# Hybrid transformer stack with three attention branches, gated merge, FFN and SSD

A Trainium2 kernel in Tile, and a series of changes to it. Each change is traced through the code, then its result is given.

Two `First` layers run three attention branches over 512 latent and 256 context tokens, merge them with tanh gates, and end in a convolutional feed-forward; the `Second` part runs SSD and sparse attention on the latent tokens. TensorE works on float32r high and low halves that `split` makes with ScalarE and VectorE, and `mm3` sums three products per weight tile in PSUM. Weights pass through `WS` streams, whose raw tiles take the two `wr` slots and whose converted halves take three `wh` and three `wl` slots. While attention runs, `fill` slips in gate projections, spilled to DRAM in `self.th`, and `ada` chunks that write two columns of `self.mod` each. Tiles share slots by tag, and a slot passes to the next tile of its tag only after the last access to the earlier one.

## The inputs

The reference program's inputs, by name, type and shape:

~~~text
x: float32 [1, 512, 1024]
c: float32 [1, 1024]
ctx: float32 [1, 256, 1024]
c_ctx: float32 [1024]
w_ada: float32 [2, 1024, 6144]
b_ada: float32 [2, 6144]
g_norm1: float32 [2, 1024]
w_in: float32 [2, 1024, 2720]
lam: float32 [2, 4, 64]
g_diff: float32 [2, 128]
g_cq: float32 [2, 256]
w_uq: float32 [2, 256, 768]
g_ckv: float32 [2, 128]
w_ukv: float32 [2, 128, 1024]
sink: float32 [2, 8]
w_branch: float32 [2, 3, 512, 1024]
w_gate: float32 [2, 1024, 3072]
b_gate: float32 [2, 3072]
w_o: float32 [2, 1024, 1024]
g_norm2: float32 [2, 1024]
w_up: float32 [2, 1024, 5632]
conv_w: float32 [2, 3, 5632]
conv_b: float32 [2, 5632]
w_down: float32 [2, 2816, 1024]
g_final: float32 [1024]
attn_norm_w_2: float32 [2, 1024]
w_in_2: float32 [2, 1024, 2964]
ssd_conv_w_2: float32 [2, 4, 1024]
ssd_conv_b_2: float32 [2, 1024]
ssd_dt_bias_2: float32 [2, 8]
ssd_a_log_2: float32 [2, 8]
ssd_d_2: float32 [2, 8]
ssd_norm_w_2: float32 [2, 512]
sc_conv_w_2: float32 [2, 3, 256]
cmp_k_pos_2: float32 [2, 32, 64]
cmp_k_w1_2: float32 [2, 2048, 128]
cmp_k_w2_2: float32 [2, 128, 64]
cmp_v_pos_2: float32 [2, 32, 64]
cmp_v_w1_2: float32 [2, 2048, 128]
cmp_v_w2_2: float32 [2, 128, 64]
w_out_2: float32 [2, 1024, 1024]
ffn_norm_w_2: float32 [2, 1024]
ffn_w_up_2: float32 [2, 1024, 5504]
ffn_conv_w_2: float32 [2, 3, 5504]
ffn_conv_b_2: float32 [2, 5504]
ffn_w_down_2: float32 [2, 2752, 1024]
final_norm_w_2: float32 [1024]
~~~

## The kernel

This version passes the check below. Parts that the changes do not touch are left out, as marked.

~~~python
import math
from contextlib import ExitStack, contextmanager
import numpy as np
import concourse.bass as bass
import concourse.tile as tile
from concourse import mybir
F32 = mybir.dt.float32
F32R = mybir.dt.float32r
BF16 = mybir.dt.bfloat16
AF = mybir.ActivationFunctionType
OP = mybir.AluOpType
AX = mybir.AxisListType
PSUM = bass.MemoryType.PSUM
P = 128
D = 1024
KD = D // P
S = 512
C = 256
T = S + C
EPS = 1e-6
NEG = -1e30
D_FF = 2816
D_FF_2 = 2752
ALL = ["pM", "pT", "po", "pT"]
LAT = (0, S)
CTX = (S, C)
class Gen:
    def __init__(self, tc, ins, outs, ctx, dbg=None):
        self.tc, self.nc, self.I, self.O, self.ctx = tc, tc.nc, ins, outs, ctx
        self.dbg = dbg
        self.n = 0
        self.nd = 0
        self.banks = ["pM"]
        self.cp = ctx.enter_context(tc.tile_pool(name="cp", bufs=1))
        self.ps = ctx.enter_context(tc.tile_pool(name="ps", bufs=1, space=PSUM))
        self.dram = ctx.enter_context(tc.tile_pool(name="dram", bufs=1, space=bass.MemoryType.DRAM))
        self.pbufs = dict(pS=2, pT=2, po=1, pM=1)
    @contextmanager
    def pool(self, W, **bufs):
        with self.tc.tile_pool(name=self.nm("wp"), bufs=1) as sb:
            self.sb, self.W, self.bufs = sb, W, bufs
            yield
    def nm(self, p):
        self.n += 1
        return f"{p}_{self.n}"
    def const(self, shape, dt=F32, name="c"):
        name = self.nm(name)
        return self.cp.tile(shape, dt, name=name, tag=name, bufs=1)
    def param(self, shape, dt=F32, name="c"):
        n = int(np.prod(shape[1:]))
        tag, b = ("K128", 24) if n <= 32 else ("K512", 6)
        assert n <= 128
        return self.cp.tile(shape, dt, name=self.nm(name), tag=tag, bufs=b)
    def t(self, tag, shape, dt=F32, name=None):
        return self.sb.tile(shape, dt, name=self.nm(name or tag), tag=tag, bufs=self.bufs[tag])
    def slot(self, tag, name="s", dt=F32):
        return self.t(tag, [P, self.W], dt, name)
    def slotr(self, tag, name="r"):
        return self.slot(tag, name, F32R)
    def small(self, w=8, name="m"):
        return self.cp.tile([P, 8], F32, name=self.nm(name), tag="sm", bufs=34)[:, :w]
    def row(self, name):
        return self.cp.tile([P, 32], F32, name=self.nm(name), tag="row", bufs=4)
    def scratch(self, w=P, name="scr"):
        return self.cp.tile([P, 256], F32, name=self.nm(name), tag="scr", bufs=2)[:, :w]
    def bank(self, tag):
        w = 1024 if tag == "pS" else 512
        return self.ps.tile([P, w], F32, name=self.nm(tag), tag=tag, bufs=self.pbufs[tag])
    def dump(self, name, aps):
        if self.dbg is None or name not in self.dbg:
            return
        dst = self.dbg[name]
        for i, ap in enumerate(aps):
            self.nc.sync.dma_start(dst[i * P:i * P + ap.shape[0], :ap.shape[-1]], ap)
    def act(self, out, in_, func=AF.Copy, **kw):
        return self.nc.scalar.activation(out, in_, func, **kw)
    def tt(self, out, a, b, op):
        return self.nc.vector.tensor_tensor(out, a, b, op=op)
    def stt(self, out, a, s, b, op0, op1):
        return self.nc.vector.scalar_tensor_tensor(out, a, s, b, op0=op0, op1=op1)
    def ptt(self, out, a, b, op):
        return self.nc.gpsimd.tensor_tensor(out, a, b, op=op)
    def mm(self, out, l, r, start, stop):
        return self.nc.tensor.matmul(out, l, r, start=start, stop=stop)
    def tr(self, out, in_):
        k = in_.shape[0]
        return self.nc.tensor.transpose(out, in_, self.ident[:k, :k])
    def split(self, hi, lo, src):
        self.act(hi, src)
        self.tt(lo, src, hi.bitcast(F32), OP.subtract)
    def mm3(self, ps, w, x):
        n = len(w)
        for i in range(n):
            (wh, wl), (xh, xl) = w[i], x[i]
            self.mm(ps, wh, xh, i == 0, False)
            self.mm(ps, wh, xl, False, False)
            self.mm(ps, wl, xh, False, i == n - 1)
# ... lines 98 to 119 left out
    def rope_tables(self, n):
        out = []
        for i in n:
            x = self.cp.tile([P, S], F32, name=self.nm("rt"), tag="rope", bufs=4)
            self.nc.sync.dma_start(x, self.I["k_rope"][i])
            out.append(x)
        return out
    def columns(self, parts, name):
# ... lines 128 to 132 left out
        for x in parts:
            k = x.shape[0]
            nc.sync.dma_start(rows[r:r + k, :x.shape[-1]], x)
            r += k
        ps = self.bank("po")
        self.tr(ps[:, :r], rows[:r, :P])
        c = self.param([P, r], name=name)
        nc.vector.tensor_copy(c, ps[:, :r])
        return c
    def wstream(self, w, r0, KT, c0, c1, cc=256, tc=128):
        return WS(self, w, r0, KT, c0, c1, cc, tc)
    def stats(self, sq, Dn, ntt, eps=EPS):
        ps = self.bank("po")
        st, rs = self.row("st"), self.row("rs")
        for tt in range(ntt):
            self.mm(ps[:, tt:tt + 1], sq[:, tt * P:(tt + 1) * P], self.ones, True, True)
        self.nc.vector.tensor_scalar(st[:, :ntt], ps[:, :ntt], 1.0 / Dn, eps, op0=OP.mult, op1=OP.add)
        self.ptt(rs[:, :ntt], st[:, :ntt], self.half[:, :ntt], OP.pow)
        return rs
    def rep(self, rs, c0, ntt):
        ps = self.bank("pS")
        for tt in range(ntt):
            c = c0 + tt
            self.mm(ps[:, tt * P:(tt + 1) * P], rs[:, c:c + 1].to_broadcast([P, P]), self.ident, True, True)
        return ps
# ... lines 158 to 188 left out
    def dense(self, wp, x, seg, M=P):
        o, w = seg
        self.nd += 1
        ps = self.bank(self.banks[self.nd % len(self.banks)])
        self.mm3(ps[:M, :w], wp, [(h[:h.shape[0], o:o + w], l[:l.shape[0], o:o + w]) for h, l in x])
        return ps[:M, :w]
    def dense_raw(self, wp, x, segs, M=P, r0=0, tag="R"):
        out = self.slot(tag, "dr")
        for sg in segs:
            ps = self.dense(wp, x, sg, M)
            self.act(out[r0:r0 + M, sg[0]:sg[0] + sg[1]], ps)
        return out
    def spill1(self, x, n, r0=0, r1=P):
        d = self.dram.tile([P, n], F32, name=self.nm("spill"), bufs=1)
        self.nc.sync.dma_start(d[r0:r1], x[r0:r1, :n])
        return d
    def load1(self, d, n, r0=0, r1=P):
        x = self.slot("L", "ld")
        self.nc.sync.dma_start(x[r0:r1, :n], d[r0:r1])
        return x
    def spill(self, h, n):
        return [self.spill1(x, n) for x in h]
    def load_tokens(self):
# ... lines 212 to 214 left out
        for half in range(2):
# ... lines 216 to 220 left out
            for k in range(4):
                ps = self.bank("pS")
                for j, r in enumerate(raws):
                    self.tr(ps[:, j * P:(j + 1) * P], r[:, k * P:(k + 1) * P])
# ... lines 225 to 228 left out
    def cond(self):
# ... lines 230 to 232 left out
        nc.sync.dma_start(rows[8:16, :P], self.I["c_ctx"].rearrange("(k p) -> k p", p=P))
        ps = self.bank("po")
        self.tr(ps[:, :16], rows[:16, :P])
        t = self.const([P, 16], name="cth")
# ... lines 237 to 244 left out
        self.tt(self.cst[:, :, 2:4], sv, self.cst[:, :, 0:2].bitcast(F32), OP.subtract)
    def ada(self, l, r0, r1, mod, bada):
        nc = self.nc
        w = self.I["w_ada"][l].rearrange("(k p) n -> p k n", p=P)
        for c in range(r0 * P, r1 * P, 256):
            raw = self.t("wr", [P, KD, 256], F32, "aw")
            nc.sync.dma_start(raw, w[:, :, c:c + 256])
            ps = self.bank("pM")
            for k in range(2):
                hi = self.t("wh", [P, 4, 256], F32R, "ah")
                lo = self.t("wl", [P, 4, 256], F32R, "al")
                self.split(hi, lo, raw[:, 4 * k:4 * k + 4])
                for j in range(4):
                    kt = 4 * k + j
                    self.mm(ps[:4, :256], self.cst[:, kt], hi[:, j], kt == 0, False)
                    self.mm(ps[:4, :256], self.cst[:, kt], lo[:, j], False, kt == 7)
            row = self.scratch(256, "mrow")[:4]
            self.act(row, ps[:4, :256])
            p2 = self.bank("pM")
            r = c // P
            for j in range(2):
                self.mm(p2[:, 2 * j:2 * j + 2], row[:, j * P:(j + 1) * P], self.sel, True, True)
            for v in range(2):
                self.tt(mod[:, v, r:r + 2], p2[:, :4].rearrange("p (j v) -> p v j", v=2)[:, v], bada[:, r:r + 2], OP.add)
class WS:
    def __init__(self, g, w, r0, rows, c0, c1, cc, tc):
        self.g, self.w, self.r0 = g, w, r0
        self.rows = [P] * rows if isinstance(rows, int) else rows
        self.c1, self.cc, self.tc = c1, cc, tc
        self.raw = self.cur = None
        self.rawr = self.curr = (0, 0)
# ... lines 276 to 301 left out
def rope(g, x, cos, sin, r0, r1, half):
    nc = g.nc
    sw = g.slot("R", "sw")
    for b in range(r0, r1, 2 * half):
        nc.sync.dma_start(sw[b:b + half, :S], x[b + half:b + 2 * half, :S])
        nc.sync.dma_start(sw[b + half:b + 2 * half, :S], x[b:b + half, :S])
    g.ptt(sw[r0:r1, :S], sw[r0:r1, :S], sin[r0:r1], OP.mult)
    g.ptt(x[r0:r1, :S], x[r0:r1, :S], cos[r0:r1], OP.mult)
    g.tt(x[r0:r1, :S], x[r0:r1, :S], sw[r0:r1, :S], OP.add)
def q_stacks(g, x, n):
    out = []
    for m in range(2):
        r = slice(64 * m, 64 * m + 64)
        o = slice(64 - 64 * m, 128 - 64 * m)
        q = g.slotr("K", "qs")
        g.act(q[r, :n], x[r, :n])
        g.tt(q[o, :n], x[r, :n], q[r, :n].bitcast(F32), OP.subtract)
        out.append(q)
    return out
def k_stacks(g, x, n, maps=(0, 1), tag="K"):
    nc = g.nc
    out = []
    for m in maps:
        r = slice(64 * m, 64 * m + 64)
        o = slice(64 - 64 * m, 128 - 64 * m)
        kh, kl = g.slotr(tag, "kh"), g.slotr(tag, "kl")
        g.act(kh[r, :n], x[r, :n])
        g.tt(kl[r, :n], x[r, :n], kh[r, :n].bitcast(F32), OP.subtract)
        nc.gpsimd.dma_start(kh[o, :n], kh[r, :n])
        nc.gpsimd.dma_start(kl[o, :n], kl[r, :n])
        out.append((kh, kl))
    return out
def v_tokens(g, x, n, pack=None, tag="K"):
    nt = n // P
    if pack is None:
        vh, vl = g.slotr(tag, "vh"), g.slotr(tag, "vl")
        packs = None
    else:
        packs = [g.slotr(tag, "vp") for _ in pack]
    for t0 in range(0, nt, 4):
        k = min(4, nt - t0)
        ps = g.bank("pT")
        for j in range(k):
            g.tr(ps[:, j * P:(j + 1) * P], x[:, (t0 + j) * P:(t0 + j + 1) * P])
        if pack is None:
            s = slice(t0 * P, (t0 + k) * P)
            g.split(vh[:, s], vl[:, s], ps[:, :k * P])
        else:
            pv = ps[:, :k * P].rearrange("p (t d) -> p t d", d=P)
            for vp, c in zip(packs, pack):
                v3 = vp.rearrange("p (t d) -> p t d", d=P)[:, t0:t0 + k]
                g.act(v3[:, :, 0:64], pv[:, :, c:c + 64])
                g.tt(v3[:, :, 64:128], pv[:, :, c:c + 64], v3[:, :, 0:64].bitcast(F32), OP.subtract)
    if pack is None:
        return [(vh[:, t * P:(t + 1) * P], vl[:, t * P:(t + 1) * P]) for t in range(nt)]
    return [[vp[:, t * P:(t + 1) * P] for t in range(nt)] for vp in packs]
def softmax_tile(g, ps, c0, c1, scale, pt, nb, sm, nsink=None):
    nc = g.nc
    mx = g.small(1, "mx")
    nc.vector.reduce_max(mx, ps[:, c0:c1], axis=AX.X)
    if nsink is None:
        nc.vector.tensor_scalar(nb, mx, -scale, None, op0=OP.mult)
    else:
        nc.vector.tensor_scalar(nb, mx, -scale, nsink, op0=OP.mult, op1=OP.min)
    g.act(pt[:, c0:c1], ps[:, c0:c1], AF.Exp, scale=scale, bias=nb, accum_out=sm)
def pv(g, jobs, ps, packed):
    units = []
    cur, used = [], 0
    for job in jobs:
        v, srcs, off = job
        n = len(srcs) * P
        if used + n > 512:
            units.append(cur)
            cur, used = [], 0
        cur.append((v, srcs, off, used))
        used += n
    units.append(cur)
    nj, ji = len(jobs), 0
    for u in units:
        pt = g.bank("pT")
        n = sum(len(x[1]) for x in u) * P
        for v, srcs, off, o in u:
            for j, s in enumerate(srcs):
                g.tr(pt[:s.shape[-1], o + j * P:o + (j + 1) * P], s)
        kk = u[0][1][0].shape[-1]
        hi = g.t("ph", [P, 512], F32R, "ph")
        lo = g.t("pl", [P, 512], F32R, "pl")
        g.split(hi[:kk, :n], lo[:kk, :n], pt[:kk, :n])
        for v, srcs, off, o in u:
            w = len(srcs) * P
            out = ps[:, off:off + w]
            h, l = hi[:kk, o:o + w], lo[:kk, o:o + w]
            first, last = ji == 0, ji == nj - 1
            if packed:
                g.mm(out, v, h, first, False)
                g.mm(out, v, l, False, last)
            else:
                g.mm(out, v[0], h, first, False)
                g.mm(out, v[0], l, False, False)
                g.mm(out, v[1], h, False, last)
            ji += 1
def unpack_heads(g, ps, y, r, o, w):
    d = y[r:r + 64, o:o + w]
    g.act(d, ps[64:128, :w])
    g.tt(d, ps[0:64, :w], d, OP.add)
class First:
    def __init__(self, g, l, h, ada_next=None):
        self.g, self.l, self.h = g, l, h
        self.ctxq = l == 0
        self.segs = [LAT, CTX]
        self.qsegs = [LAT, CTX] if self.ctxq else [LAT]
        self.nq = T if self.ctxq else S
# ... lines 414 to 450 left out
    def mods(self, which):
        g = self.g
        o = 0 if which == 1 else 24
        A, B = [], []
# ... lines 455 to 460 left out
        return A, B
    def ada(self, r0, r1):
        self.g.ada(self.l, r0, r1, self.mod, self.bada)
    def win(self, c0, c1, cc=256):
        return self.g.wstream(self.g.I["w_in"][self.l], 0, KD, c0, c1, cc)
    def branch_a(self):
        g, l, nc = self.g, self.l, self.g.nc
        u = self.u
        sc = 64 ** -0.5
        wq, wk, wv = self.win(0, 512, P), self.win(512, 1024, P), self.win(1024, 1536, P)
        out = []
        for h in range(4):
            q = g.dense_raw(wq.get(h * P, P), u, self.qsegs)
            rope(g, q, g.cos64, g.sin64, 0, P, 32)
            qs = q_stacks(g, q, self.nq)
            k = g.dense_raw(wk.get(512 + h * P, P), u, self.segs)
            rope(g, k, g.cos64, g.sin64, 0, P, 32)
            ks = k_stacks(g, k, T)
            v = g.dense_raw(wv.get(1024 + h * P, P), u, self.segs)
            vt = v_tokens(g, v, T)
            y = g.slot("P", "ya")
            groups = [([0, 1], True), ([2, 3], True)] + ([([4, 5], False)] if self.ctxq else [])
            for qts, lat in groups:
                c0 = 0 if lat else S
                ws = []
                for qt in qts:
                    sm = g.small(2, "sm")
                    pp = []
                    for m in range(2):
                        ps = g.bank("pS")
                        qa = qs[m][:, qt * P:(qt + 1) * P]
                        kh, kl = ks[m]
                        for o, w in ([LAT] if lat else []) + [CTX]:
                            g.mm(ps[:, o:o + w], qa, kh[:, o:o + w], True, False)
                            g.mm(ps[:, o:o + w], qa, kl[:, o:o + w], False, True)
                        p = g.slot("P", "p")
                        nb = g.small(1, "nb")
                        softmax_tile(g, ps, c0, T, sc, p, nb, sm[:, m:m + 1])
                        pp.append(p)
                    r = g.small(2, "r")
                    nc.vector.reciprocal(r, sm)
                    nc.gpsimd.tensor_scalar(pp[1][:, c0:], pp[1][:, c0:], r[:, 1:2], self.nlam, op0=OP.mult, op1=OP.mult)
                    g.stt(pp[0][:, c0:], pp[0][:, c0:], r[:, 0:1], pp[1][:, c0:], OP.mult, OP.add)
                    ws.append(pp[0])
                po = g.bank("po")
                kts = range(6) if lat else range(4, 6)
                jobs = [(vt[kt], [w[:, kt * P:(kt + 1) * P] for w in ws], 0) for kt in kts]
                pv(g, jobs, po, False)
                g.act(y[:, qts[0] * P:qts[0] * P + 256], po[:, :256])
            sq = g.slot("P", "sq")
            g.act(sq[:, :self.nq], y[:, :self.nq], AF.Square)
            ntt = self.nq // P
            rp = g.rep(g.stats(sq, P, ntt), 0, ntt)
            g.stt(y[:, :self.nq], y[:, :self.nq], self.gd, rp[:, :self.nq], OP.mult, OP.mult)
            g.dump(f"ya{l}_{h}", [y[:, :self.nq]])
            out.append(g.spill1(y, self.nq))
        return out
    def branch_b(self):
        g, l, nc, I = self.g, self.l, self.g.nc, self.g.I
        u, nq = self.u, self.nq
        sc = 96 ** -0.5
        w = self.win(1536, 1952)
        cq = [g.dense_raw(w.get(1536 + j * P, P), u, self.qsegs) for j in range(2)]
        rq = g.stats(g.sumsq(cq, nq), 256, nq // P)
        rp = g.rep(rq, 0, nq // P)
        qn = []
        for j in range(2):
            hl = (g.slotr("K", "cqh"), g.slotr("K", "cql"))
            g.stt(cq[j][:, :nq], cq[j][:, :nq], self.gcq[:, j:j + 1], rp[:, :nq], OP.mult, OP.mult)
            g.split(hl[0][:, :nq], hl[1][:, :nq], cq[j][:, :nq])
            qn.append(hl)
        ckv = g.dense_raw(w.get(1792, P), u, self.segs)
        rk = g.stats(g.sumsq([ckv], T), P, T // P)
        rp = g.rep(rk, 0, T // P)
        kvn = (g.slotr("K", "kvh"), g.slotr("K", "kvl"))
        g.stt(ckv, ckv, self.gckv, rp[:, :T], OP.mult, OP.mult)
        g.split(kvn[0], kvn[1], ckv)
        kr = g.dense_raw(w.get(1920, 32), u, self.segs, 32, r0=64)
        rope(g, kr, g.cosb, g.sinb, 64, 96, 16)
        krx = g.slotr("K", "krx")
        g.split(krx[64:96], krx[96:128], kr[64:96])
        self.projections()
        wuq = g.wstream(I["w_uq"][l], 0, 2, 0, 768, 384, 384)
        wkv = g.wstream(I["w_ukv"][l], 0, 1, 0, 1024, 1024, 1024)
        out = []
        def pro(h):
            q = g.dense_raw(wuq.get(h * 96, 96), qn, self.qsegs, 96)
            rope(g, q, g.cosb, g.sinb, 64, 96, 16)
            qh, ql = g.slotr("K", "qh"), g.slotr("K", "ql")
            g.split(qh[:96, :nq], ql[:96, :nq], q[:96, :nq])
            kv = g.dense_raw(wkv.get(h * P, P), [kvn], self.segs)
            kh, kl = g.slotr("K", "kh"), g.slotr("K", "kl")
            g.split(kh[:64], kl[:64], kv[:64])
            nc.gpsimd.dma_start(kh[64:96], krx[64:96])
            nc.gpsimd.dma_start(kl[64:96], krx[96:128])
            vp = v_tokens(g, kv, T, [64])[0]
            return qh, ql, kh, kl, vp
        st = pro(0)
        for h in range(8):
            if h % 2 == 0:
                y = g.slot("P", "yb")
            qh, ql, kh, kl, vp = st
            groups = [([0, 1], True), ([2, 3], True)] + ([([4, 5], False)] if self.ctxq else [])
            for qts, lat in groups:
                c0 = 0 if lat else S
                ws = []
                for qt in qts:
                    ps = g.bank("pS")
                    cs = slice(qt * P, (qt + 1) * P)
                    for o, w in ([LAT] if lat else []) + [CTX]:
                        g.mm(ps[:, o:o + w], qh[:96, cs], kh[:96, o:o + w], True, False)
                        g.mm(ps[:, o:o + w], qh[:96, cs], kl[:96, o:o + w], False, False)
                        g.mm(ps[:, o:o + w], ql[:96, cs], kh[:96, o:o + w], False, True)
                    p, nb, sm = g.slot("P", "p"), g.small(1, "nb"), g.small(2, "sm")
                    softmax_tile(g, ps, c0, T, sc, p, nb, sm[:, 0:1])
                    nc.vector.reciprocal(sm[:, 1:2], sm[:, 0:1])
                    nc.gpsimd.tensor_scalar(p[:, c0:], p[:, c0:], sm[:, 1:2], 1.0, op0=OP.mult, op1=OP.mult)
                    ws.append(p)
                po = g.bank("po")
                kts = range(6) if lat else range(4, 6)
                pv(g, [(vp[kt], [w[:, kt * P:(kt + 1) * P] for w in ws], 0) for kt in kts], po, True)
                unpack_heads(g, po, y, 64 * (h % 2), qts[0] * P, len(qts) * P)
            if h < 7:
                st = pro(h + 1)
            self.fill(h)
            if h % 2:
                g.dump(f"yb{l}_{h // 2}", [y[:, :nq]])
                out.append(g.spill1(y, nq))
        return out
    def branch_c(self):
        g, l, nc, I = self.g, self.l, self.g.nc, self.g.I
        u, nq = self.u, self.nq
        sc = 64 ** -0.5
        k = g.load1(self.pk, T)
        rope(g, k, g.cos64, g.sin64, 0, P, 32)
        ks = k_stacks(g, k, T, tag="K")
        v = g.load1(self.pv, T)
        vps = v_tokens(g, v, T, [0, 64], "K")
        out = []
        for j in range(4):
            q = g.load1(self.pq[j], nq)
            rope(g, q, g.cos64, g.sin64, 0, P, 32)
            qs = q_stacks(g, q, nq)
            y = g.slot("P", "yc")
            kh, kl = ks[j // 2]
            vp = vps[j // 2]
            for m in range(2):
                hd = 2 * j + m
                sk, nsk = self.sink[:, hd:hd + 1], self.nsink[:, hd:hd + 1]
                groups = [([0, 1, 2, 3], True)] + ([([4, 5], False)] if self.ctxq else [])
                for qts, lat in groups:
                    n = len(qts)
                    nb, sm, es = g.small(4, "nb"), g.small(4, "sm"), g.small(4, "es")
                    ws, base = [], []
                    for i, qt in enumerate(qts):
                        ps = g.bank("pS")
                        qa = qs[m][:, qt * P:(qt + 1) * P]
                        g.mm(ps[:, S:T], qa, kh[:, S:T], True, False)
                        g.mm(ps[:, S:T], qa, kl[:, S:T], False, True)
                        c0 = S
                        if lat:
                            b0, b1 = max(qt - 1, 0), min(qt + 2, 4)
                            c0 = S - (b1 - b0) * P
                            g.mm(ps[:, c0:S], qa, kh[:, b0 * P:b1 * P], True, False)
                            g.mm(ps[:, c0:S], qa, kl[:, b0 * P:b1 * P], False, False)
                            if qt < 3:
                                g.mm(ps[:, S - P:S], g.identb, g.masks[:, P:], False, qt == 0)
                            if qt > 0:
                                g.mm(ps[:, c0:c0 + P], g.identb, g.masks[:, :P], False, True)
                            base.append(c0 - b0 * P)
                        p = g.slot("P", "p")
                        softmax_tile(g, ps, c0, T, sc, p, nb[:, i:i + 1], sm[:, i:i + 1], nsk)
                        ws.append((p, c0))
                    g.act(es[:, :n], nb[:, :n], AF.Exp, bias=sk)
                    g.tt(sm[:, :n], sm[:, :n], es[:, :n], OP.add)
                    nc.vector.reciprocal(es[:, :n], sm[:, :n])
                    for i, (p, c0) in enumerate(ws):
                        nc.gpsimd.tensor_scalar(p[:, c0:T], p[:, c0:T], es[:, i:i + 1], 1.0, op0=OP.mult, op1=OP.mult)
                    po = g.bank("po")
                    jobs = [(vp[kt], [p[:, kt * P:(kt + 1) * P] for p, _ in ws], 0) for kt in (4, 5)]
                    if lat:
                        for kt in range(4):
                            a0, a1 = max(kt - 1, 0), min(kt + 2, 4)
                            jobs.append((vp[kt], [ws[a][0][:, base[a] + kt * P:base[a] + (kt + 1) * P] for a in range(a0, a1)], a0 * P))
                    pv(g, jobs, po, True)
                    unpack_heads(g, po, y, 64 * m, qts[0] * P, n * P)
                self.fill(8 + hd)
            g.dump(f"yw{l}_{j}", [y[:, :nq]])
            out.append(y)
        return out
    def projections(self):
        g, u, nq = self.g, self.u, self.nq
        w = self.win(1952, 2720)
        self.pq = [g.spill1(g.dense_raw(w.get(1952 + j * P, P), u, self.qsegs, tag="L"), nq) for j in range(4)]
        self.pk = g.spill1(g.dense_raw(w.get(2464, P), u, self.segs, tag="L"), T)
        self.pv = g.spill1(g.dense_raw(w.get(2592, P), u, self.segs, tag="L"), T)
    def gate(self, d):
        g = self.g
        th = g.slot("L", "th")
        wt = self.wg.get(d * P, P)
        for o, wd in self.qsegs:
            g.act(th[:, o:o + wd], g.dense(wt, self.u, (o, wd)), AF.Tanh, scale=0.5, bias=self.hbg[:, d:d + 1])
        self.th.append(g.spill1(th, self.nq))
    def fill(self, i):
        for d in range(i * 12 // 16, (i + 1) * 12 // 16):
            self.gate(2 * d)
            self.gate(2 * d + 1)
        self.ada(16 + 2 * i, 18 + 2 * i)
    def merge(self, n, y, merged):
        g, l, I = self.g, self.l, self.g.I
        wb = g.wstream(I["w_branch"][l][n], 0, 4, 0, D, 512, 256)
        for d in range(KD):
            if n == 2:
                merged.append(g.slot("K", "mg"))
            m = merged[d]
            th = g.load1(self.th[n * KD + d], self.nq)
            w = wb.get(d * P, P)
            for o, wd in self.qsegs:
                ps = g.dense(w, y, (o, wd))
                t = th[:, o:o + wd]
                if n == 2:
                    g.stt(m[:, o:o + wd], t, 1.0, ps, OP.add, OP.mult)
                else:
                    g.stt(t, t, 1.0, ps, OP.add, OP.mult)
                    g.ptt(m[:, o:o + wd], m[:, o:o + wd], t, OP.add)
    def project(self, merged, sp):
        g, l, I = self.g, self.l, self.g.I
        nq = self.nq
        ms = []
        for m in merged:
            hl = (g.slotr("U", "mh"), g.slotr("U", "ml"))
            g.split(hl[0][:, :nq], hl[1][:, :nq], m[:, :nq])
            ms.append(hl)
        gm = []
        for v in range(len(self.qsegs)):
            c = g.param([P, 8], name="gm")
            g.nc.vector.tensor_scalar(c, self.mod[:, v, 16:24], 0.5, None, op0=OP.mult)
            gm.append(c)
        wo = g.wstream(I["w_o"][l], 0, KD, 0, D)
        h = []
        for d in range(KD):
            w = wo.get(d * P, P)
            x, y = g.load1(sp[d], nq), g.slot("P", "h")
            for v, (o, wd) in enumerate(self.qsegs):
                ps = g.dense(w, ms, (o, wd))
                g.stt(y[:, o:o + wd], ps, gm[v][:, d:d + 1], x[:, o:o + wd], OP.mult, OP.add)
            h.append(y)
        return h
    def run(self):
        g, l, nc = self.g, self.l, self.g.nc
        n = self.nq
        A, B = self.mods(1)
        self.u = g.norm_mod(self.h, self.segs, A, B)
        sp = g.spill(self.h, n)
        ya = self.branch_a()
        self.wg = g.wstream(g.I["w_gate"][l], 0, KD, 0, 3 * D)
        self.th = []
        yb = self.branch_b()
        yc = self.branch_c()
        merged = []
        g.banks = ALL
        for i, y in ((2, yc), (0, ya), (1, yb)):
            hs = []
            for x in y:
                x = x if i == 2 else g.load1(x, n)
                hl = (g.slotr("U", "yh"), g.slotr("U", "yl"))
                g.split(hl[0][:, :n], hl[1][:, :n], x[:, :n])
                hs.append(hl)
            self.merge(i, hs, merged)
        h = self.project(merged, sp)
        for i in range(KD):
            g.dump(f"hm{l}_{i}", [h[i][:, :n]])
        g.banks = ["pM"]
        A, B = self.mods(2)
        u2 = g.norm_mod(h, self.qsegs, A, B)
        I = g.I
        ffn(g, u2, h, self.qsegs, I["w_up"][l], I["w_down"][l], D_FF, self.cw, self.cb, (0, 44 // 2), 1,
            [self.mod[:, v, 40:48] for v in range(2)])
        for i in range(KD):
            g.dump(f"h{l}_{i}", [h[i][:, :n]])
        return h
def conv_tile(g, ps, seg, out, cw, cb, c, lead, M):
    o, w = seg
    nt = len(cw)
    g.act(out[:M, o:o + w], ps, AF.Identity, scale=cw[lead][:M, c:c + 1], bias=cb[:M, c:c + 1])
    for j in range(nt):
        d = j - lead
        if d == 0:
            continue
        a, b = max(0, -d), w - max(0, d)
        x = out[:M, o + a:o + b]
        g.stt(x, ps[:, a + d:b + d], cw[j][:M, c:c + 1], x, OP.mult, OP.add)
def ffn(g, u, h, segs, w_up, w_down, dff, cw, cb, coff, lead, scale):
    n = sum(s[1] for s in segs)
    nt = (dff + P - 1) // P
    g.banks = ALL
    wg = g.wstream(w_up, 0, KD, 0, dff)
    wv = g.wstream(w_up, 0, KD, dff, 2 * dff)
    for t0 in range(0, nt, 4):
        ts = list(range(t0, min(t0 + 4, nt)))
        hs = []
        for p0 in range(0, len(ts), 2):
            pair = ts[p0:p0 + 2]
            gates = []
            for t in pair:
                M = min(P, dff - t * P)
                x = g.slot("R", "gt")
                w = wg.get(t * P, M)
                for sg in segs:
                    conv_tile(g, g.dense(w, u, sg, M), sg, x, cw, cb, coff[0] + t, lead, M)
                g.act(x[:M, :n], x[:M, :n], AF.Silu)
                gates.append(x)
            for t, gt in zip(pair, gates):
                M = min(P, dff - t * P)
                x = g.slot("R", "vl")
                w = wv.get(dff + t * P, M)
                for sg in segs:
                    conv_tile(g, g.dense(w, u, sg, M), sg, x, cw, cb, coff[1] + t, lead, M)
# ... lines 779 to 781 left out
                hs.append(hl)
        wd = g.wstream(w_down, t0 * P, [min(P, dff - t * P) for t in ts], 0, D, 512, 256)
        for d in range(KD):
            w = wd.get(d * P, P)
            for v, (o, wid) in enumerate(segs):
# ... lines 787 to 790 left out
                else:
                    g.stt(x, ps, scale[v][:, d:d + 1], x, OP.mult, OP.add)
    g.banks = ["pM"]
class Second:
    def __init__(self, g, l, h):
        self.g, self.l, self.h = g, l, h
# ... lines 797 to 811 left out
        def half(a):
            out = []
            for o in (0, D_FF_2):
                out += [row(a[o:o + 2688]), a[o + 2688:o + D_FF_2].rearrange("(k p) -> k p", k=1)]
            return out
# ... lines 817 to 830 left out
    def win(self, c0, c1, cc=256):
        return self.g.wstream(self.g.I["w_in_2"][self.l], 0, KD, c0, c1, cc)
    def scalars(self):
        g, l, nc = self.g, self.l, self.g.nc
# ... lines 835 to 843 left out
        g.act(x[:44, :S], ps)
        pt = g.bank("po")
        for t in range(4):
            g.tr(pt[:, t * 44:(t + 1) * 44], x[:44, t * P:(t + 1) * P])
# ... lines 848 to 871 left out
        g.tt(a, self.dt, bc(self.aneg), OP.mult)
        ps = g.bank("po")
        for ch in range(2):
            t0 = 2 * ch
# ... lines 876 to 889 left out
    def conv_silu(self, ws, c, j):
        g = self.g
        x, t = g.slot("R", "xc"), g.slot("P", "xt")
        ps = g.dense(ws.get(c, P), self.u, LAT)
        conv_tile(g, ps, LAT, x, self.hcw, self.hcb, j, 3, P)
        g.act(t, x, AF.Tanh)
        g.stt(x, t, 1.0, x, OP.add, OP.mult)
        return x
    def ssd(self):
# ... lines 899 to 901 left out
        for gr in range(2):
# ... lines 903 to 909 left out
            for t in range(4):
                ps = g.bank("pT")
                for j in range(2):
                    g.tr(ps[:, j * P:(j + 1) * P], xs[j][:, t * P:(t + 1) * P])
# ... lines 914 to 920 left out
                if t < 2:
# ... lines 922 to 925 left out
                    xws.append(xw)
            bt = g.bank("pT")
            for t in range(2):
                g.tr(bt[:, t * P:(t + 1) * P], Bf[:, t * P:(t + 1) * P])
            bth = g.slotr("K", "bt")
            g.split(bth[:, 0:256], bth[:, 256:512], bt[:, :256])
            st = g.bank("pM")
            for t in range(2):
                xh, xl = xws[t][:, 0:256], xws[t][:, 256:512]
# ... lines 935 to 941 left out
            for lt in range(2):
                cs = slice((2 + lt) * P, (3 + lt) * P)
                ps = g.bank("pM")
                g.mm(ps[:, :256], Ch[:, cs], s0[:, 0:256], True, False)
                g.mm(ps[:, :256], Ch[:, cs], s0[:, 256:512], False, False)
# ... lines 947 to 952 left out
            for ch in range(2):
                ps = g.bank("pM")
                b = 2 * ch * P
                for s0_, n0, w in ((b, 0, 256), (b + P, 256, P)):
# ... lines 957 to 965 left out
            for j in range(2):
                y = g.slot("Y", "yd")
                for m in range(2):
                    h = 2 * j + m
                    hd = 4 * gr + h
                    po = g.bank("po")
                    for ch in range(2):
                        t0 = 2 * ch
                        ps = g.bank("pS")
                        for i, (t, mask) in enumerate(((t0, True), (t0 + 1, False), (t0 + 1, True))):
                            o = ps[:, i * P:(i + 1) * P]
                            g.mm(o, self.acs[:, t, hd:hd + 1].to_broadcast([P, P]), g.ident, True, not mask)
                            if mask:
                                g.mm(o, g.identb, g.masks[:, :P], False, True)
                        e = g.slot("P", "dec")
                        g.act(e[:, 0:256], ps[:, 0:256], AF.Exp, bias=self.nacs[:, t0, hd:hd + 1])
                        g.act(e[:, 256:384], ps[:, 256:384], AF.Exp, bias=self.nacs[:, t0 + 1, hd:hd + 1])
                        g.tt(e[:, :384], e[:, :384], cbs[ch][:, :384], OP.mult)
                        mh, ml = g.t("ph", [P, 512], F32R, "mh"), g.t("pl", [P, 512], F32R, "ml")
                        g.split(mh[:, :384], ml[:, :384], e[:, :384])
                        o = po[:, ch * 256:ch * 256 + 256]
                        g.mm(o, packs[t0][:, h], mh[:, 0:256], True, False)
                        g.mm(o, packs[t0][:, h], ml[:, 0:256], False, False)
                        o = po[:, ch * 256 + P:ch * 256 + 256]
                        g.mm(o, packs[t0 + 1][:, h], mh[:, 256:384], False, False)
                        g.mm(o, packs[t0 + 1][:, h], ml[:, 256:384], False, True)
                    unpack_heads(g, po, y, 64 * m, 0, S)
                pt = g.bank("pT")
                for lt in range(2):
                    g.tr(pt[:, lt * P:(lt + 1) * P], yo[lt][:, j * P:(j + 1) * P])
# ... lines 996 to 1047 left out
    def compress(self, kv):
# ... lines 1049 to 1055 left out
        for half in range(2):
# ... lines 1057 to 1063 left out
            blks.append(b)
        hid = g.bank("po")
        for half in range(2):
            bh, bl = g.slotr("K", "bh"), g.slotr("K", "bl")
# ... lines 1068 to 1091 left out
        nc.vector.tensor_scalar(t, t, 0.5, None, op0=OP.mult)
        ps = g.bank("po")
        g.tr(ps[:, :64], t)
        ht = g.scratch(name="ht")
        nc.vector.tensor_copy(ht[:, :64], ps[:, :64])
        w2 = g.scratch(name="w2")
        for i, n in enumerate("kv"):
            nc.sync.dma_start(w2[:, i * 64:(i + 1) * 64], I[f"cmp_{n}_w2_2"][l])
        ps = g.bank("po")
        g.mm(ps[:64, 0:32], w2[:, 0:64], ht[:, 0:32], True, True)
        g.mm(ps[:32, 64:128], ht[:, 32:64], w2[:, 64:128], True, True)
# ... lines 1103 to 1110 left out
    def nsa(self):
# ... lines 1112 to 1125 left out
        for j in range(2):
            q = g.dense_raw(wq.get(2312 + j * P, P), u, [LAT])
            rope(g, q, g.cos2, g.sin2, 0, P, 32)
            qs += q_stacks(g, q, S)
        ps = g.bank("po")
        for h in range(4):
            for qt in range(4):
# ... lines 1133 to 1153 left out
        for h in range(4):
# ... lines 1155 to 1157 left out
            for qt in range(4):
                ps = g.bank("pS")
                n = (qt + 1) * P
                qa = qs[h][:, qt * P:(qt + 1) * P]
                for b in range(2):
# ... lines 1163 to 1175 left out
                    wsl[b].append(p)
            po = g.bank("po")
            jobs = []
            for b in range(2):
                for kt in range(4):
                    jobs.append((vps[b][kt], [wsl[b][q][:, kt * P:(kt + 1) * P] for q in range(kt, 4)], kt * P))
            jobs.insert(1, (vc[0:32, 0:P], [p4[:, h, q] for q in range(4)], 0))
            pv(g, jobs, po, True)
            unpack_heads(g, po, y, 64 * (h % 2), 0, S)
            if h % 2:
                g.dump(f"2yn{l}_{h // 2}", [y[:, :S]])
# ... lines 1187 to 1190 left out
    def run(self):
# ... lines 1192 to 1198 left out
        h = self.h
        g.banks = ALL
        wo = g.wstream(I["w_out_2"][l], 0, KD, 0, D)
        for d in range(KD):
            ps = g.dense(wo.get(d * P, P), y, LAT)
            g.tt(h[d], h[d], ps, OP.add)
            g.dump(f"2hm{l}_{d}", [h[d][:, :S]])
        g.banks = ["pM"]
        u2 = g.norm_mod(h, [LAT], [self.gf], None)
        ffn(g, u2, h, [LAT], I["ffn_w_up_2"][l], I["ffn_w_down_2"][l], D_FF_2, self.fw, self.fb, (0, 22), 2, None)
# ... lines 1209 to 1211 left out
def consts():
# ... lines 1213 to 1217 left out
    def axial(dim):
        nf = dim // 4
        inv = np.float32(10000.0) ** (-np.arange(nf, dtype=np.float32) / np.float32(nf))
        inv = inv.astype(np.float32)
        rows = np.repeat(np.arange(S // 64, dtype=np.float32), 64)
        cols = np.tile(np.arange(64, dtype=np.float32), S // 64)
        ang = np.concatenate([rows[:, None] * inv, cols[:, None] * inv], axis=-1).astype(np.float32)
        return np.cos(ang).astype(np.float32).T, np.sin(ang).astype(np.float32).T
    def table(cs, rep):
        c, s = cs
        return [np.tile(np.concatenate([c, c], 0), (rep, 1)), np.tile(np.concatenate([-s, s], 0), (rep, 1))]
# ... lines 1229 to 1240 left out
def norm_plain(g, h, gcol):
    rs = g.stats(g.sumsq(h, S), D, S // P)
    rp = g.rep(rs, 0, S // P)
    for k in range(KD):
        g.stt(h[k][:, :S], h[k][:, :S], gcol[:, k:k + 1], rp[:, :S], OP.mult, OP.mult)
    return h
def store(g, h):
    nc = g.nc
    for t in range(S // P):
        for half in range(2):
            ps = g.bank("pT")
            for j in range(4):
                g.tr(ps[:, j * P:(j + 1) * P], h[4 * half + j][:, t * P:(t + 1) * P])
            o = g.slot("P", "o")
            nc.vector.tensor_copy(o[:, :512], ps)
            nc.sync.dma_start(g.O["out"][0, t * P:(t + 1) * P, half * 512:(half + 1) * 512], o[:, :512])
def build(tc, ins, outs, dbg=None, start=0, stop=9):
    with ExitStack() as ctx:
# ... lines 1259 to 1262 left out
        with g.pool(T, U=16, K=14, R=4, P=8, L=3, wr=2, wh=3, wl=3, ph=3, pl=3):
            h = g.load_tokens()
            if start == 0:
                g.cond()
                g.cos64, g.sin64, g.cosb, g.sinb = g.rope_tables(range(4))
                for l in range(2):
                    f = First(g, l, h)
                    f.params()
                    f.ada(0, 16)
                    h = f.run()
                    if stop == l:
# ... lines 1274 to 1292 left out
_INS = ["x", "c", "ctx", "c_ctx", "w_ada", "b_ada", "g_norm1", "w_in", "lam", "g_diff", "g_cq", "w_uq", "g_ckv",
# ... lines 1294 to 1298 left out
def kernel(**inputs):
# ... lines 1300 to 1304 left out
    ins = {n: nc.dram_tensor(n, a.shape, mybir.dt.from_np(a.dtype), kind="ExternalInput").ap()
           for n, a in arrays.items()}
    outs = {"out": nc.dram_tensor("out", (1, S, D), F32, kind="ExternalOutput").ap()}
# ... lines 1308 to 1312 left out
~~~

## The check

Each version is built for the chip and then run in the instruction-level simulator with its race detector on. The run must end, and the outputs must be finite and agree with the reference within bounds. A version can fail by a data race (a PSUM bank conflict among them), a semaphore race, a deadlock, NaN or inf, wrong values, a read of memory that it has not written, or a refusal by the build. The simulator fills memory that was never written with NaN and refuses most reads of bytes that still belong to an earlier tile. Tile gives a tile its slot at its first write; tiles of one tag take their slots in the order in which the code first writes them, while other ready work may be reordered; a deadlock over slots is found when the kernel is built.

## Change 1, to the kernel above

~~~diff
--- before.py
+++ after.py
@@ -21,7 +21,7 @@
 NEG = -1e30
 D_FF = 2816
 D_FF_2 = 2752
-ALL = ["pM", "pT", "po", "pT"]
+ALL = ["pM", "pT", "pM", "po"]
 LAT = (0, S)
 CTX = (S, C)
 class Gen:
@@ -539,7 +539,7 @@
         rope(g, kr, g.cosb, g.sinb, 64, 96, 16)
         krx = g.slotr("K", "krx")
         g.split(krx[64:96], krx[96:128], kr[64:96])
-        self.projections()
+        self.fill(0)
         wuq = g.wstream(I["w_uq"][l], 0, 2, 0, 768, 384, 384)
         wkv = g.wstream(I["w_ukv"][l], 0, 1, 0, 1024, 1024, 1024)
         out = []
@@ -582,7 +582,7 @@
                 unpack_heads(g, po, y, 64 * (h % 2), qts[0] * P, len(qts) * P)
             if h < 7:
                 st = pro(h + 1)
-            self.fill(h)
+            self.fill(h + 1)
             if h % 2:
                 g.dump(f"yb{l}_{h // 2}", [y[:, :nq]])
                 out.append(g.spill1(y, nq))
@@ -594,6 +594,7 @@
         k = g.load1(self.pk, T)
         rope(g, k, g.cos64, g.sin64, 0, P, 32)
         ks = k_stacks(g, k, T, tag="K")
+        self.fill(9)
         v = g.load1(self.pv, T)
         vps = v_tokens(g, v, T, [0, 64], "K")
         out = []
@@ -644,7 +645,7 @@
                             jobs.append((vp[kt], [ws[a][0][:, base[a] + kt * P:base[a] + (kt + 1) * P] for a in range(a0, a1)], a0 * P))
                     pv(g, jobs, po, True)
                     unpack_heads(g, po, y, 64 * m, qts[0] * P, n * P)
-                self.fill(8 + hd)
+                self.fill(10 + hd)
             g.dump(f"yw{l}_{j}", [y[:, :nq]])
             out.append(y)
         return out
@@ -662,10 +663,11 @@
             g.act(th[:, o:o + wd], g.dense(wt, self.u, (o, wd)), AF.Tanh, scale=0.5, bias=self.hbg[:, d:d + 1])
         self.th.append(g.spill1(th, self.nq))
     def fill(self, i):
-        for d in range(i * 12 // 16, (i + 1) * 12 // 16):
+        for d in range(i * 12 // 18, (i + 1) * 12 // 18):
             self.gate(2 * d)
             self.gate(2 * d + 1)
-        self.ada(16 + 2 * i, 18 + 2 * i)
+        if i < 16:
+            self.ada(16 + 2 * i, 18 + 2 * i)
     def merge(self, n, y, merged):
         g, l, I = self.g, self.l, self.g.I
         wb = g.wstream(I["w_branch"][l][n], 0, 4, 0, D, 512, 256)
@@ -715,6 +717,7 @@
         ya = self.branch_a()
         self.wg = g.wstream(g.I["w_gate"][l], 0, KD, 0, 3 * D)
         self.th = []
+        self.projections()
         yb = self.branch_b()
         yc = self.branch_c()
         merged = []
~~~

The change moves `projections` ahead of `branch_b`, spreads the gates over eighteen `fill` calls with `ada` in the first sixteen, and lists `pM` twice in `ALL`. Two things are to be checked: whether the `fill` calls write every entry of `self.th` and every `self.mod` column before its reader, and whether each `pM` tile's readers come before the next `pM` tile's first write.

`branch_b` calls `self.fill(0)` and `self.fill(h + 1)`, so i = 0 to 8; `branch_c` calls `self.fill(9)` and `self.fill(10 + hd)`, so i = 9 to 17. The bound `i * 12 // 18` rises from 0 to 12 over these calls, giving one pair each at i = 1, 2, 4, 5, 7, 8, 10, 11, 13, 14, 16 and 17. The 24 gates enter `self.th` once each, in order. `ada` writes two columns at i = 0 to 15, that is 16 to 47, after `f.ada(0, 16)`; i = 15 falls in `branch_c`. `project`, `self.mods(2)` and the `40:48` slice all come later in `run`. `projections` spills `self.pk`, `self.pv` and `self.pq` before `branch_c` loads them.

`pM` has one slot. In the new `ALL` it stands at positions 0 and 2, with a `pT` or `po` tile in between. `merge` and `project` read each tile in the `stt` after `dense`, and `conv_tile` finishes its reads before returning. In `ada`, `self.act(row, ps[:4, :256])` reads the first tile before `p2` is written. No reader needs a later `pM` tile.

Verdict: it passes the check.

Result: the version passed the check.

## Change 2, to the kernel above

~~~diff
--- before.py
+++ after.py
@@ -34,7 +34,7 @@
         self.cp = ctx.enter_context(tc.tile_pool(name="cp", bufs=1))
         self.ps = ctx.enter_context(tc.tile_pool(name="ps", bufs=1, space=PSUM))
         self.dram = ctx.enter_context(tc.tile_pool(name="dram", bufs=1, space=bass.MemoryType.DRAM))
-        self.pbufs = dict(pS=2, pT=2, po=1, pM=1)
+        self.pbufs = dict(pS=2, pT=1, po=1, pM=2)
     @contextmanager
     def pool(self, W, **bufs):
         with self.tc.tile_pool(name=self.nm("wp"), bufs=1) as sb:
~~~

The change gives the PSUM tag `pT` one buffer instead of two and the tag `pM` two instead of one. Two things are to be checked: whether every `pT` tile's last read can be issued without waiting on a later `pT` tile, in `pv`, `ssd` and the `ALL` rotation, and whether all tags in `pbufs` together fit the eight PSUM banks.

In `pv` each unit transposes into `pt`, and `g.split(hi[:kk, :n], lo[:kk, :n], pt[:kk, :n])` is its last read; the matmuls take `hi` and `lo` from SBUF. That split needs a `ph` and a `pl` slot, of which the printed pool has three each, and these are freed by matmuls of earlier units, so it waits on no later `pT` tile. `v_tokens` reads its tile within the same trip of `t0`. In `ssd`, `bt` is read by the `g.split` that follows its transposes, and `ps` and `pt` are rebound at each trip of their loops; `conv_silu` runs `dense` on `pM`.

Under `ALL`, `pT` stands at positions 1 and 3, with another bank's `dense` in between, and each tile is read by the `stt`, `tt` or `conv_tile` after its own `dense`. One slot therefore circulates.

A `pS` tile is 1024 fp32, 4 KiB, so two take four banks; `pT`, `po` and `pM` tiles are 512 fp32, 2 KiB each. 4 + 1 + 1 + 2 = 8, the number of 2 KiB banks per partition that the Trainium skill's page "PSUM — Partial Sum Buffer" states.

Verdict: it passes the check.

Result: the version passed the check.

## Change 3, on top of change 1

~~~diff
--- before.py
+++ after.py
@@ -21,7 +21,7 @@
 NEG = -1e30
 D_FF = 2816
 D_FF_2 = 2752
-ALL = ["pM", "pT", "pM", "po"]
+ALL = ["pM", "pT", "po", "pT"]
 LAT = (0, S)
 CTX = (S, C)
 class Gen:
~~~

The change sets `ALL` back to `["pM", "pT", "po", "pT"]`, so `dense` takes `pT` twice and `pM` once in each round of four. Two things are to be checked: whether each `po` tile that `dense` takes is read out before the next `po` tile's first write, and whether the two `pT` buffers suffice for `merge`, `project` and `ffn`.

`dense` picks `self.banks[self.nd % len(self.banks)]`, so with four names `po` comes up once in four calls. `merge` reads the tile in the `g.stt` after `g.dense`, `project` does the same, and `conv_tile` does its `act` and every `stt` on `ps` before it returns to the loop that calls `dense` again. The other operands of these reads, such as `th`, `m`, `x` and the `cw` columns, lie in SBUF and need no later bank. `branch_c`'s last `po` tile is read by `unpack_heads` before `g.banks = ALL`, and `g.banks = ["pM"]` is set before `norm_mod` follows. The single `po` slot is free at each first write.

`pT` stands at positions 1 and 3. With two buffers, it is enough that a `pT` tile is read out before the second `pT` tile after it, which is four `dense` calls away; its reader directly follows its own call. Segments are 512 or 256 columns wide and a `pT` tile has 512, so one tile holds each result. `merge`, `project` and `ffn` call neither `pv` nor `v_tokens`, so two buffers suffice.

Verdict: it passes the check.

Result: the version passed the check.

## Change 4, on top of change 1

~~~diff
--- before.py
+++ after.py
@@ -34,7 +34,7 @@
         self.cp = ctx.enter_context(tc.tile_pool(name="cp", bufs=1))
         self.ps = ctx.enter_context(tc.tile_pool(name="ps", bufs=1, space=PSUM))
         self.dram = ctx.enter_context(tc.tile_pool(name="dram", bufs=1, space=bass.MemoryType.DRAM))
-        self.pbufs = dict(pS=2, pT=2, po=1, pM=1)
+        self.pbufs = dict(pS=2, pT=1, po=1, pM=2)
     @contextmanager
     def pool(self, W, **bufs):
         with self.tc.tile_pool(name=self.nm("wp"), bufs=1) as sb:
@@ -594,7 +594,6 @@
         k = g.load1(self.pk, T)
         rope(g, k, g.cos64, g.sin64, 0, P, 32)
         ks = k_stacks(g, k, T, tag="K")
-        self.fill(9)
         v = g.load1(self.pv, T)
         vps = v_tokens(g, v, T, [0, 64], "K")
         out = []
~~~

The change gives `pT` one PSUM buffer and `pM` two, and removes the call `self.fill(9)` from `branch_c`. Two things are to be checked: whether every `pT` tile can be read out before the next one's first write with a single buffer, and whether the remaining `fill` calls write every `self.mod` column and `self.th` entry that is read later.

In `pv` the split into `hi` and `lo` is the last read of `pt`, and it precedes the next unit's transposes; `v_tokens` reads its tile in the same trip. `ALL` lists `pT` once in four, and the reader follows its `dense`. One `pT` slot circulates, and 4 + 1 + 1 + 2 banks make eight.

The remaining calls are `self.fill(0)` and `self.fill(h + 1)`, i = 0 to 8, and `self.fill(10 + hd)`, i = 10 to 17. For i = 9 the gate range is 108 // 18 = 6 to 120 // 18 = 6, empty, so `self.th` still receives all 24 gates in order. But `fill` also calls `self.ada(16 + 2 * i, 18 + 2 * i)`, and i = 9 is the call whose share is columns 34 and 35. i = 8 writes 32 and 33, and i = 10 writes 36 and 37.

`project` takes columns 16 to 23 of `self.mod` and `ffn` gets 40 to 47; `self.mods(2)` starts at `o` = 24 and, as `mods(1)` needs the sixteen columns of `f.ada(0, 16)`, takes the sixteen between. It runs after `project` and reads columns 34 and 35 of `mod`, which were never written.

Verdict: it reads memory that it has not written, or goes out of bounds.

Result: the version read memory that it had not written, or went out of bounds.

~~~text
RuntimeError: Attempt to read data for sbuf tensor mod_71_255 (id: 62) accessed memory that's partially uninitialized
~~~
